# A change to a kernel

A Trainium2 kernel in Tile. Each change is traced through the code before it is run; then its result is given, and at the end why.

## The inputs

From the reference program:

~~~python
D_MODEL = 1024
BATCH = 1
SEQ = 256
DEPTH = 2
RET_HEADS = 4
RET_DK = 64
RET_DV = 128
RET_CHUNK = 128
ROPE_BASE = 10000.0
POOL_GROUPS = 4
POOL_DIM = 128
POOL_WINDOWS = (2, 4, 8, 16)
GDN_HEADS = 4
GDN_DK = 128
GDN_DV = 128
GDN_CONV = 4
GDN_CHUNK = 64
BRANCH_W = 512
N_BRANCH = 3
MOE_GROUPS = 4
MOE_EXPERTS_PER_GROUP = 4
MOE_TOP_K = 2
MOE_HIDDEN = 512
N_EXPERTS = MOE_GROUPS * MOE_EXPERTS_PER_GROUP
DEEPNORM_ALPHA = (2 * DEPTH) ** 0.25
DEEPNORM_BETA = (8 * DEPTH) ** -0.25
LN_EPS = 1e-5
RMS_EPS = 1e-6
IN_SIZES = (RET_HEADS * RET_DK, RET_HEADS * RET_DK, RET_HEADS * RET_DV, RET_HEADS * RET_DV,
            POOL_GROUPS * POOL_DIM,
            GDN_HEADS * GDN_DK, GDN_HEADS * GDN_DK, GDN_HEADS * GDN_DV, GDN_HEADS * GDN_DV,
            GDN_HEADS, GDN_HEADS,
            N_BRANCH * D_MODEL)
IN_COLS = sum(IN_SIZES)
kernel_name = "hybrid_retention_pool_gdn_hiermoe_deepnorm"
~~~

The reference program's inputs, by name, type and shape:

~~~text
x: float32 [1, 256, 1024]
w_in: float32 [2, 1024, 7176]
pool_w: float32 [2, 4, 128, 128]
pool_scale: float32 [2, 512]
conv_w: float32 [2, 4, 1536]
A_log: float32 [2, 4]
dt_bias: float32 [2, 4]
gdn_norm_w: float32 [2, 128]
w_branch: float32 [2, 3, 512, 1024]
w_out: float32 [2, 1024, 1024]
ln1_g: float32 [2, 1024]
ln1_b: float32 [2, 1024]
router_coarse_w: float32 [2, 1024, 4]
router_coarse_b: float32 [2, 4]
router_fine_w: float32 [2, 1024, 16]
router_fine_b: float32 [2, 16]
w_gate: float32 [2, 16, 1024, 512]
w_up: float32 [2, 16, 1024, 512]
w_down: float32 [2, 16, 512, 1024]
ln2_g: float32 [2, 1024]
ln2_b: float32 [2, 1024]
~~~

## The kernel

This version passes the check below. Parts that the changes do not touch are left out, as marked.

~~~python
import math
from contextlib import ExitStack
import numpy as np
import concourse.bass as bass
import concourse.tile as tile
from concourse import mybir
from concourse._compat import with_exitstack
F32 = mybir.dt.float32
F32R = mybir.dt.float32r
I32 = mybir.dt.int32
BF16 = mybir.dt.bfloat16
AF = mybir.ActivationFunctionType
ALU = mybir.AluOpType
AX = mybir.AxisListType
ET = mybir.EngineType
PSUM = bass.MemoryType.PSUM
P = 128
T = 256
D = 1024
# ... lines 20 to 24 left out
SLOTS = 32
NE = 16
BIG = 1e30
COL = {"rqk": 0, "rv": 512, "rg": 1024, "pu": 1536, "gq": 2048, "gk": 2560, "gv": 3072, "gz": 3584,
       "ba": 4096, "gate": 4104}
GROUPS = (0, 2, 1, 3)
# ... lines 31 to 45 left out
def make_consts():
# ... lines 47 to 63 left out
    for w in WINDOWS:
        cnt = np.minimum(t + 1, w)
# ... lines 66 to 84 left out
def trunk(ctx: ExitStack, tc: tile.TileContext, x, w_in, pool_w, pool_scale, conv_w, A_log, dt_bias, gdn_norm_w,
# ... lines 86 to 89 left out
    cpool = ctx.enter_context(tc.tile_pool(name="cpool", bufs=1))
# ... lines 91 to 93 left out
    pg_ = ctx.enter_context(tc.tile_pool(name="pg", bufs=1, space=PSUM))
    uid = [0]
    def mk(shape, tag, dt=F32, bufs=1, pool_=None):
        uid[0] += 1
        return (pool_ or pool).tile(shape, dt, tag=tag, name=f"{tag}_{uid[0]}", bufs=bufs)
    def ps_a():
        return mk([P, 512], "a", bufs=4, pool_=pa)
    turn = [0]
    def ps_t():
        turn[0] += 1
        if turn[0] > 0 and turn[0] % 4 == 0:
            return mk([P, 512], "g", bufs=1, pool_=pg_)
        return mk([P, 512], "t", bufs=3, pool_=pt)
    def ps4():
        return ps_t().rearrange("p (h i) -> p h i", h=4)
    def ps2():
        return ps_t().rearrange("p (h i) -> p h i", h=2)
    def page(tag, dt=F32, bufs=1, n=1024):
        return mk([P, n], tag, dt, bufs)
    def h4(t):
        return t.rearrange("p (h i) -> p h i", h=4)
# ... lines 115 to 117 left out
        if name in dbg:
            nc.gpsimd.dma_start(dbg[name], ap)
    def small(tag, shape, dt=F32, bufs=1):
        return mk(shape, "s_" + tag, dt, bufs)
    xt = cpool.tile([P, 2, D], F32, name="xt")
    cst = cpool.tile([P, DENSE_0], F32, name="cst")
    for b in range(2):
        nc.sync.dma_start(xt[:, b, :], x[0, b * P:(b + 1) * P, :])
        if b == 0:
# ... lines 127 to 132 stand in the diff
            return cst[:, o:o + w]
        if o < DENSE_1:
            return Mb[8][:, o - DENSE_0:o - DENSE_0 + w]
        return Mb[9][:, o - DENSE_1:o - DENSE_1 + w]
    ident, lt, maskd, tri, ones = C("ident"), C("lt"), C("maskd"), C("tri"), C("ones")
    sel8, selr, sel4 = C("sel8"), C("selr"), C("sel4")
    mlev = C("mlev").rearrange("p (l i) -> p l i", l=6)
    iota = C("iota")
    band0 = C("band")[:, 0:1024].rearrange("p (g t) -> p g t", g=4)
    band1 = C("band")[:, 1024:1536].rearrange("p (g t) -> p g t", g=4)
    decay = C("decay").rearrange("p (h t) -> p h t", h=4)
    cosb = C("cos").rearrange("p (b f) -> p b f", b=2)
    sinb = C("sin").rearrange("p (b f) -> p b f", b=2)
# ... lines 146 to 158 left out
    ring = list(R)
    def unit(src, cond=None):
        r = ring.pop(0)
        ring.append(r)
        view = r.rearrange("p (a b) -> p a b", a=src.shape[1])
        if cond is None:
            nc.sync.dma_start(view, src)
        else:
            nc.sync.dma_start(view, src, cond=cond)
        return view
    def rows(ap2):
        return ap2.rearrange("(p k) c -> p k c", p=P)
    def kp(ap2):
        return ap2.rearrange("(k p) c -> p k c", p=P)
    last_pow = [None]
# ... lines 174 to 177 left out
        last_pow[0] = nc.gpsimd.tensor_tensor(r, ve, C("mhalf")[:, 0:n], op=ALU.pow)
        return r
    def layer_norm(b, halves, g_bc, b_bc):
# ... lines 181 to 196 left out
        if b == 0:
            s = slice(512, 1024)
            nc.scalar.activation(xt[:, b, s], halves[1], AF.Identity, bias=nmr, scale=r)
            nc.gpsimd.tensor_mul(xt[:, b, s], xt[:, b, s], g_bc[:, s])
            nc.gpsimd.tensor_add(xt[:, b, s], xt[:, b, s], b_bc[:, s])
    def bcast(t, src, n):
        nc.gpsimd.dma_start(t[:, 0:n], src.to_broadcast([P, n]))
        return t[:, 0:n]
    def transpose_rows(src, b, evac):
        s = src.rearrange("p (c k) -> p k c", k=8)
        for q in range(2):
            p = ps4()
            for j in range(4):
                nc.tensor.transpose(p[:, j, :], s[:, 4 * q + j, :], ident)
            evac(p, slice(4 * q, 4 * q + 4), slice(b * P, (b + 1) * P))
    def split_evac(hi, lo):
        def f(p, ks, ts_):
            nc.scalar.copy(hi[:, ks, ts_], p)
# ... lines 215 to 222 stand in the diff
        return wh, wl
    def mm3(acc, hi, lo, wh, wl, first, last):
        nc.tensor.matmul(acc, hi, wh, start=first, stop=False)
        nc.tensor.matmul(acc, lo, wh, start=False, stop=False)
        nc.tensor.matmul(acc, hi, wl, start=False, stop=last)
    def mh(t):
        return t[:, None, :].to_broadcast([P, 4, P])
    def flat(v):
# ... lines 231 to 238 stand in the diff
            acc = [ps_a(), ps_a()]
            for hf in range(2):
                u = unit(rows(w_in[l])[:, 4 * hf:4 * hf + 4, c0:c0 + 512])
                for q in range(2):
                    wh, wl = split_w(flat(u[:, 2 * q:2 * q + 2, :]))
                    for kk in range(2):
                        k = 4 * hf + 2 * q + kk
                        s = slice(kk * 512, kk * 512 + 512)
                        for b in range(2):
                            mm3(acc[b], xh[:, k, tbs[b]], xl[:, k, tbs[b]], wh[:, s], wl[:, s], k == 0, k == 7)
# ... lines 249 to 255 stand in the diff
                load_prep()
            if ci == 2:
                nc.sync.dma_start(Mb[8][:, 0:DENSE_1 - DENSE_0], consts[:, DENSE_0:DENSE_1])
                nc.sync.dma_start(Mb[9][:, 0:CONST_W - DENSE_1], consts[:, DENSE_1:CONST_W])
            for hp in range(2):
                p = ps2()
                for hh in range(2):
                    h = 2 * hp + hh
                    for b in range(2):
                        nc.tensor.transpose(p[:, hh, tbs[b]], tok[:, b, h * P:(h + 1) * P], ident)
                for hh in range(2):
                    h = 2 * hp + hh
# ... lines 268 to 270 left out
                    nc.scalar.activation(cv[:, h, :], p[:, hh, :], AF.Identity, scale=w(3))
# ... lines 272 to 279 left out
        def sm(tag, shape=None):
# ... lines 281 to 320 left out
        for s, src in ((0, K), (1, Q)):
# ... lines 322 to 330 left out
        for hh in range(2):
# ... lines 332 to 341 left out
        brk, rqs = sm("brk"), sm("rqs")
# ... lines 343 to 350 left out
        pg = ps_t()[:, 0:8]
        nc.tensor.matmul(pg, lt, g.rearrange("p b h -> p (b h)"), start=True, stop=True)
        nc.vector.tensor_copy(gp.rearrange("p b h -> p (b h)"), pg)
        for b in range(2):
            gb = ps4()
# ... lines 356 to 408 left out
        for lev in range(1, 6):
            for b in range(2):
                ul = h4(page("ul", bufs=2, n=512))
# ... lines 412 to 415 left out
                zs = h4(page("zs", bufs=2, n=512))
# ... lines 417 to 440 left out
        for b in range(2):
            po = ps4()
            vn = h4(page("ul", bufs=2, n=512))
            for c in range(2):
# ... lines 445 to 466 left out
                else:
                    last = 64 * c + 63
                    for h in range(4):
                        nc.vector.scalar_tensor_tensor(Sst[:, h, :], Sst[:, h, :], E[:, b, h, last:last + 1],
                                                       p[:, h, :], op0=ALU.mult, op1=ALU.add)
            junk = page("t2", bufs=2, n=512)
            for h in range(4):
                nc.scalar.activation(GO[:, b, h, :], po[:, h, :], AF.Identity, scale=rqs[:, b, h:h + 1])
                nc.scalar.activation(junk[:, 0:P], GO[:, b, h, :], AF.Square, accum_out=oss[:, b, h:h + 1])
        nc.vector.tensor_scalar_mul(oss, oss, 1.0 / P)
        orr = rstd_of(oss.rearrange("p b h -> p (b h)"), 8, RMS_EPS, "orr")
        orr = orr.rearrange("p (b h) -> p b h", b=2)
        dump(f"gdn_o{l}", GO)
        mixed = [None, None]
        def new_y():
            return mk([P, 4, T], "yh", F32R), mk([P, 4, T], "yl", F32R)
        def lift(r, yh, yl):
# ... lines 484 to 490 stand in the diff
                    nc.scalar.activation(gates[b][:, half * 512:half * 512 + 512], acc[b], AF.Sigmoid)
            acc = [[ps_a(), ps_a()], [ps_a(), ps_a()]]
            us = [unit(kp(w_branch[l, r])[:, 2 * hf:2 * hf + 2, :]) for hf in range(2)]
            for half in range(2):
                s = slice(half * 512, half * 512 + 512)
                ws = [split_w(u[:, :, s], 512) for u in us]
                order = [(k, b) for k in range(2) for b in range(2)] + [(k, b) for b in range(2) for k in (2, 3)]
                for k, b in order:
                    wh, wl = ws[k // 2]
                    c = slice(k % 2 * 512, k % 2 * 512 + 512)
                    mm3(acc[b][half], yh[:, k, tbs[b]], yl[:, k, tbs[b]], wh[:, c], wl[:, c], k == 0, k == 3)
                for b in range(2):
                    if first:
                        nc.vector.tensor_tensor(mixed[b][:, s], acc[b][half], gates[b][:, s], op=ALU.mult)
                    else:
                        nc.vector.tensor_tensor(gates[b][:, s], acc[b][half], gates[b][:, s], op=ALU.mult)
                        (nc.gpsimd if r == 0 else nc.vector).tensor_add(mixed[b][:, s], mixed[b][:, s], gates[b][:, s])
        def transpose_y(src, b, yh, yl):
            p = ps4()
            for h in range(4):
                nc.tensor.transpose(p[:, h, :], src[:, h, :], ident)
# ... lines 512 to 518 stand in the diff
        rv = bh4(Mb[7][:, 0:1024])
        for b in range(2):
            nc.scalar.copy(rv[:, b], h4(acc[b]))
        rot = Mb[6][:, 0:1024].rearrange("p (b c) -> p b c", b=2)
        qkT = Mb[6][:, 1024:2048].rearrange("p (j t) -> p j t", j=4)
        for b in range(2):
            src = rtok[:, b, :].rearrange("p (h s f) -> p h s f", h=8, s=2)
            dst = rot[:, b, :].rearrange("p (h s f) -> p h s f", h=8, s=2)
            xc = page("t2", bufs=2, n=512).rearrange("p (h s f) -> p h s f", h=8, s=2)
            xs = page("t2", bufs=2, n=512).rearrange("p (h s f) -> p h s f", h=8, s=2)
            nc.gpsimd.tensor_mul(xc, src, cosb[:, b, None, None, :].to_broadcast([P, 8, 2, 32]))
            nc.gpsimd.tensor_mul(xs, src, sinb[:, b, None, None, :].to_broadcast([P, 8, 2, 32]))
            nc.vector.tensor_sub(dst[:, :, 0, :], xc[:, :, 0, :], xs[:, :, 1, :])
            nc.vector.tensor_add(dst[:, :, 1, :], xs[:, :, 0, :], xc[:, :, 1, :])
            p = ps4()
# ... lines 534 to 538 left out
        for hh in range(2):
# ... lines 540 to 549 left out
        for b in range(2):
# ... lines 551 to 555 left out
            nc.scalar.copy(ro[:, b], p)
# ... lines 557 to 559 left out
        rrs = rstd_of(rmv[:, :, 1], 8, LN_EPS, "rrs")
        acc = proj(COL["rg"])
        sg = bh4(Mb[6][:, 1024:2048])
        for b in range(2):
            nc.scalar.activation(sg[:, b], h4(acc[b]), AF.Silu)
        for b in range(2):
            for h in range(4):
                nc.vector.tensor_scalar(ro[:, b, h, :], ro[:, b, h, :], rmv[:, 4 * b + h, 0:1],
                                        rrs[:, 4 * b + h:4 * b + h + 1], op0=ALU.subtract, op1=ALU.mult)
# ... lines 569 to 578 stand in the diff
        for q in range(2):
            p = ps2()
            for gg in range(2):
                gi = 2 * q + gg
                gs = slice(gi * P, (gi + 1) * P)
                nc.tensor.matmul(p[:, gg, 0:P], pu[:, 0, gs], band0[:, gi, 0:P], start=True, stop=True)
                nc.tensor.matmul(p[:, gg, P:T], pu[:, 0, gs], band0[:, gi, P:T], start=True, stop=False)
                nc.tensor.matmul(p[:, gg, P:T], pu[:, 1, gs], band1[:, gi, :], start=False, stop=True)
            nc.vector.tensor_copy(pT[:, 2 * q:2 * q + 2, :], p)
            p = ps2()
            for gg in range(2):
                gi = 2 * q + gg
                nc.tensor.matmul(p[:, gg, :], pw[:, gi, :], pT[:, gi, :], start=True, stop=True)
            for gg in range(2):
                gi = 2 * q + gg
# ... lines 594 to 598 left out
        yh, yl = new_y()
        for b in range(2):
            transpose_y(ro[:, b], b, yh, yl)
        lift(0, yh, yl)
        acc = proj(COL["gz"])
        nwb = bcast(sm("row", [P, P]), gdn_norm_w[l:l + 1, :], P)
        nwz = Dm
        for b in range(2):
            nc.scalar.activation(nwz[:, b], h4(acc[b]), AF.Silu)
            nc.gpsimd.tensor_mul(nwz[:, b], nwz[:, b], mh(nwb))
            for h in range(4):
                nc.vector.scalar_tensor_tensor(GO[:, b, h, :], GO[:, b, h, :], orr[:, b, h:h + 1], nwz[:, b, h, :],
                                               op0=ALU.mult, op1=ALU.mult)
        yh, yl = new_y()
        for b in range(2):
            transpose_y(GO[:, b], b, yh, yl)
# ... lines 615 to 626 stand in the diff
            ws = [split_w(u[:, kk, :]) for kk in range(2)]
            order = [(kk, b) for kk in range(2) for b in range(2)] if u4 < 3 else [(kk, b) for b in range(2) for kk in range(2)]
            for kk, b in order:
                k = 2 * u4 + kk
                wh, wl = ws[kk]
                for half in range(2):
                    s = slice(half * 512, half * 512 + 512)
                    mm3(acc[b][half], mxh[:, k, tbs[b]], mxl[:, k, tbs[b]], wh[:, s], wl[:, s], k == 0, k == 7)
        for b in range(2):
            for half in range(2):
                s = slice(half * 512, half * 512 + 512)
                nc.vector.scalar_tensor_tensor(xt[:, b, s], xt[:, b, s], ALPHA, acc[b][half], op0=ALU.mult, op1=ALU.add)
            layer_norm(b, [xt[:, b, 0:512], xt[:, b, 512:1024]], lng, lnb)
        dump(f"x1_{l}", xt)
        wr = small("wsm", [P, 8, 32])
        nc.vector.memset(wr, 0.0)
        nc.gpsimd.dma_start(wr[:, :, 0:4], rows(rc_w[l]))
        nc.gpsimd.dma_start(wr[:, :, 4:20], rows(rf_w[l]))
        rbn, rb = small("rbn", [P, 20]), small("rb", [P, 20])
        nc.gpsimd.dma_start(rbn[:, 0:4], rc_b[l:l + 1, :].to_broadcast([P, 4]))
        nc.gpsimd.dma_start(rbn[:, 4:20], rf_b[l:l + 1, :].to_broadcast([P, 16]))
# ... lines 648 to 654 stand in the diff
            transpose_rows(xt[:, b, :], b, ev32)
        p = ps_t()
        for i in range(2):
            for j in range(4):
                k = 4 * i + j
                nc.tensor.matmul(p[32 * j:32 * j + 32, 0:T], wr[:, k, :], xT[:, k, :],
                                 start=i == 0, stop=i == 1, tile_position=(0, 32 * j))
        part = page("zs", bufs=2, n=512)
        nc.vector.tensor_copy(part[:, 0:T], p[:, 0:T])
        plg = ps_t()[:, 0:40].rearrange("p (b c) -> p b c", b=2)
        for b in range(2):
            routed = nc.tensor.matmul(plg[:, b, :], part[:, tbs[b]], selr, start=True, stop=True)
        lg = small("lg", [P, 2, 20])
        nc.vector.tensor_tensor(lg, plg, rb[:, None, :].to_broadcast([P, 2, 20]), op=ALU.add)
        acc = [[ps_a(), ps_a()], [ps_a(), ps_a()]]
        aid = small("row", [P, P])
        nc.gpsimd.tensor_scalar_mul(aid, ident, ALPHA)
        def start_acc(b, after):
            with tc.issue_after(after.ins):
# ... lines 674 to 685 stand in the diff
        other = lg5[:, :, None, :].to_broadcast([P, 10, 4, 4])
        own = lg5[:, :, :, None].to_broadcast([P, 10, 4, 4])
        ge, gt = (page("ul", bufs=2, n=160).rearrange("p (b x) -> p b x", b=2) for _ in range(2))
        beat = small("beat", [P, 2, 5, 4])
        nc.vector.tensor_tensor(ge.rearrange("p b (g e o) -> p (b g) e o", g=5, e=4), other, own, op=ALU.is_ge)
        nc.vector.tensor_tensor(gt.rearrange("p b (g e o) -> p (b g) e o", g=5, e=4), other, own, op=ALU.is_gt)
        nc.vector.tensor_tensor(ge, ge, C("before")[:, None, :].to_broadcast([P, 2, 80]), op=ALU.mult)
        nc.vector.tensor_tensor(ge, ge, gt, op=ALU.max)
        nc.vector.tensor_reduce(beat.rearrange("p b g e -> p (b g e)"),
                                ge.rearrange("p b (x o) -> p (b x) o", o=4), axis=AX.X, op=ALU.add)
        ohg = small("ohg", [P, 2, 4])
        nc.vector.tensor_scalar(ohg, beat[:, :, 0, :], 0.0, None, op0=ALU.is_equal)
        fine = beat[:, :, 1:5, :]
        og = ohg[:, :, :, None].to_broadcast([P, 2, 4, 4])
        sel = small("sel", [P, 2, 4, 4], BF16)
        for b in range(2):
            nc.vector.scalar_tensor_tensor(sel[:, b].rearrange("p e g -> p g e"), fine[:, b], 1.5, og[:, b],
                                           op0=ALU.is_lt, op1=ALU.mult)
        sel = sel.rearrange("p b e g -> p (b e g)")
        pp = ps_t()[:, 0:48]
        nc.tensor.matmul(pp[:, 0:32], trib, sel, start=True, stop=False)
# ... lines 707 to 734 stand in the diff
        e2, w1 = small("e2", [P, 2]), small("w1", [P, 2])
        for b in range(2):
            nc.vector.scalar_tensor_tensor(oh1[:, b], fine[:, b], 0.0, og[:, b], op0=ALU.is_equal, op1=ALU.mult)
            nc.vector.scalar_tensor_tensor(oh2[:, b], fine[:, b], 1.0, og[:, b], op0=ALU.is_equal, op1=ALU.mult)
        nc.vector.tensor_reduce(mx, lg[:, :, 0:4], axis=AX.X, op=ALU.max)
        nc.vector.tensor_sub(dif, oh2, oh1)
        nc.vector.tensor_sub(ce, lg[:, :, 0:4], b4(mx))
        nc.vector.tensor_mul(dif, dif, lg[:, :, 4:20].rearrange("p b (g e) -> p b g e", g=4))
        nc.scalar.activation(ce, ce, AF.Exp)
        nc.vector.tensor_reduce(e2, dif.rearrange("p b g e -> p b (g e)"), axis=AX.X, op=ALU.add)
        nc.vector.tensor_reduce(pg, ce, axis=AX.X, op=ALU.add)
        nc.scalar.activation(e2, e2, AF.Exp)
        nc.vector.reciprocal(pg, pg)
        nc.vector.tensor_scalar_add(w1, e2, 1.0)
        nc.vector.reciprocal(w1, w1)
        nc.vector.tensor_mul(w1, w1, pg)
        nc.vector.tensor_mul(e2, e2, w1)
        comb = small("comb", [P, 2, 4, 4])
        for b in range(2):
            nc.vector.tensor_scalar_mul(oh1[:, b], oh1[:, b], w1[:, b:b + 1])
        for b in range(2):
            nc.vector.scalar_tensor_tensor(comb[:, b].rearrange("p e g -> p g e"), oh2[:, b], e2[:, b:b + 1], oh1[:, b],
# ... lines 757 to 951 stand in the diff
    for b in range(2):
        nc.sync.dma_start(out[0, b * P:(b + 1) * P, :], xt[:, b, :])
_INS = ["x", "w_in", "pool_w", "pool_scale", "conv_w", "A_log", "dt_bias", "gdn_norm_w", "w_branch", "w_out",
        "ln1_g", "ln1_b", "router_coarse_w", "router_coarse_b", "router_fine_w", "router_fine_b",
        "w_gate", "w_up", "w_down", "ln2_g", "ln2_b"]
_OUTS = [((1, T, D), "float32")]
def kernel(**inputs):
    import concourse.bacc as _bacc
    from concourse.bass_utils import run_bass_kernel_spmd as _run
# ... lines 961 to 963 left out
    for name in _INS + ["consts"]:
        a = np.ascontiguousarray(inputs[name])
        arrays[f"in_{name}_dram"] = a
        args.append(nc.dram_tensor(f"in_{name}_dram", a.shape, mybir.dt.from_np(a.dtype), kind="ExternalInput").ap())
    for i, (shape, dtype) in enumerate(_OUTS):
        dt = mybir.dt.from_np(np.dtype(dtype))
        args.append(nc.dram_tensor(f"out_{i}_dram", shape, dt, kind="ExternalOutput").ap())
# ... lines 971 to 974 left out
~~~

## The check

Each version is built for the chip and then run in the instruction-level simulator with its race detector on. The run must end, and the outputs must be finite and agree with the reference within bounds. A version can fail by a data race, a semaphore race, a deadlock, NaN or inf, wrong values, a read of memory that it has not written, or a refusal by the build. The simulator fills memory that was never written with NaN and refuses most reads of bytes that still belong to an earlier tile. Tile gives a tile its slot at its first write; tiles of one tag take their slots in the order in which the code first writes them, while other ready work may be reordered; a deadlock over slots is found when the kernel is built.

## Change 1, to the kernel above

~~~diff
--- before.py
+++ after.py
@@ -127,6 +127,14 @@
             nc.sync.dma_start(cst[:, 0:FIRST_W], consts[:, 0:FIRST_W])
     R = [mk([P, 2048], f"R{i}") for i in range(5)]
     Mb = [mk([P, 2048], f"M{i}") for i in range(10)]
+    T16 = mk([P, 2048], "T16")
+    toks = [T16[:, 0:1024], T16[:, 1024:2048]]
+    whs, wls = [], []
+    def nxt(slots):
+        slots.append(slots.pop(0))
+        return slots[-1]
+    def slots(dt):
+        return [mk([P, 2048], n, dt) for n in ("X1", "X2", "W0", "W1")]
     def C(name):
         o, w = CONST[name]
         if o < DENSE_0:
@@ -215,8 +223,8 @@
             nc.vector.tensor_sub(lo[:, ks, ts_], p, hi[:, ks, ts_])
         return f
     def split_w(src, n=None):
-        wh = mk([P, 1024], "wh", F32R, 3)
-        wl = mk([P, 1024], "wl", F32R, 2)
+        wh = nxt(whs)
+        wl = nxt(wls)
         h, lo = (wh, wl) if n is None else (w.rearrange("p (k n) -> p k n", n=n) for w in (wh, wl))
         nc.scalar.copy(h, src)
         nc.vector.tensor_sub(lo, src, h)
@@ -231,8 +239,10 @@
         return v.rearrange("p a b -> p (a b)")
     tbs = [slice(0, P), slice(P, T)]
     for l in range(DEPTH):
-        xh = mk([P, 8, T], "xh", F32R)
-        xl = mk([P, 8, T], "xl", F32R)
+        X1, X2, W0, W1 = slots(F32R)
+        whs[:] = [W0[:, 0:1024], W0[:, 1024:2048], mk([P, 1024], "W2", F32R)]
+        wls[:] = [W1[:, 0:1024], W1[:, 1024:2048]]
+        xh, xl = (t.rearrange("p (k t) -> p k t", k=8) for t in (X1, X2))
         for b in range(2):
             transpose_rows(xt[:, b, :], b, split_evac(xh, xl))
         def proj(c0):
@@ -249,7 +259,7 @@
             return acc
         def gdn_conv(which, ci, cv):
             acc = proj(COL[which])
-            tok = page("tok", bufs=2).rearrange("p (b c) -> p b c", b=2)
+            tok = nxt(toks).rearrange("p (b c) -> p b c", b=2)
             for b in range(2):
                 nc.scalar.copy(tok[:, b, :], acc[b])
             if l == 0 and ci == 1:
@@ -484,7 +494,7 @@
             first = mixed[0] is None
             if first:
                 mixed[:] = [page(f"mix{b}") for b in range(2)]
-            gates = [page("tok", bufs=2) for b in range(2)]
+            gates = [nxt(toks) for b in range(2)]
             for half in range(2):
                 acc = proj(COL["gate"] + r * 1024 + half * 512)
                 for b in range(2):
@@ -512,7 +522,7 @@
             nc.scalar.copy(yh[:, :, tbs[b]], p)
             nc.vector.tensor_sub(yl[:, :, tbs[b]], p, yh[:, :, tbs[b]])
         acc = proj(COL["rqk"])
-        rtok = page("tok", bufs=2).rearrange("p (b c) -> p b c", b=2)
+        rtok = nxt(toks).rearrange("p (b c) -> p b c", b=2)
         for b in range(2):
             nc.scalar.copy(rtok[:, b, :], acc[b])
         acc = proj(COL["rv"])
@@ -569,10 +579,10 @@
             nc.gpsimd.tensor_mul(ro[:, b], ro[:, b], sg[:, b])
         dump(f"ret{l}", ro)
         acc = proj(COL["pu"])
-        pu = page("tok", bufs=2).rearrange("p (b c) -> p b c", b=2)
+        pu = nxt(toks).rearrange("p (b c) -> p b c", b=2)
         for b in range(2):
             nc.scalar.copy(pu[:, b, :], acc[b])
-        pw = h4(page("t2", bufs=2, n=512))
+        pw = h4(Mb[7][:, 0:512])
         nc.gpsimd.dma_start(pw, pool_w[l].rearrange("g c d -> c g d"))
         pT = sc0
         yh, yl = new_y()
@@ -615,12 +625,11 @@
         lift(2, yh, yl)
         for b in range(2):
             dump(f"mixed{l}_{b}", mixed[b])
-        mxh = mk([P, 8, T], "xh", F32R)
-        mxl = mk([P, 8, T], "xl", F32R)
+        mxh, mxl = xh, xl
         for b in range(2):
             transpose_rows(mixed[b], b, split_evac(mxh, mxl))
-        lng = bcast(page("tok", bufs=2), ln1_g[l:l + 1, :], D)
-        lnb = bcast(page("tok", bufs=2), ln1_b[l:l + 1, :], D)
+        lng = bcast(nxt(toks), ln1_g[l:l + 1, :], D)
+        lnb = bcast(nxt(toks), ln1_b[l:l + 1, :], D)
         acc = [[ps_a(), ps_a()], [ps_a(), ps_a()]]
         for u4 in range(4):
             u = unit(rows(w_out[l])[:, 2 * u4:2 * u4 + 2, :])
@@ -648,7 +657,8 @@
         for at, g in enumerate(GROUPS):
             nc.gpsimd.tensor_copy(rb[:, at:at + 1], rbn[:, g:g + 1])
             nc.gpsimd.tensor_copy(rb[:, 4 + 4 * at:8 + 4 * at], rbn[:, 4 + 4 * g:8 + 4 * g])
-        xT = mk([P, 8, T], "xh")
+        X1, X2, W0, W1 = slots(F32)
+        xT = X1.rearrange("p (k t) -> p k t", k=8)
         def ev32(p, ks, ts_):
             nc.scalar.copy(xT[:, ks, ts_], p)
         for b in range(2):
@@ -674,12 +684,6 @@
                 for half in range(2):
                     nc.tensor.matmul(acc[b][half], aid, xt[:, b, half * 512:half * 512 + 512], start=True, stop=False)
         start_acc(0, routed)
-        xth = [mk([P, D], "wh", F32R, 3) for b in range(2)]
-        xtl = [mk([P, D], "wl", F32R, 2) for b in range(2)]
-        for b in range(2):
-            nc.scalar.copy(xth[b], xt[:, b, :])
-            with tc.issue_after(last_pow[0].ins):
-                nc.gpsimd.tensor_sub(xtl[b], xt[:, b, :], xth[b])
         def b4(t):
             return t[:, :, None].to_broadcast([P, 2, 4])
         lg5 = lg.rearrange("p b (g e) -> p (b g) e", g=5)
@@ -707,28 +711,36 @@
         nc.tensor.matmul(pp[:, 16:32], onesb, sel[:, 0:16], start=False, stop=True)
         nc.tensor.matmul(pp[:, 32:48], onesb, sel[:, 0:16], start=True, stop=False)
         counted = nc.tensor.matmul(pp[:, 32:48], onesb, sel[:, 16:32], start=False, stop=True)
-        start_acc(1, counted)
         pos = small("pos", [P, 2, 16])
         nc.vector.scalar_tensor_tensor(pos.rearrange("p b e -> p (b e)"), pp[:, 0:32], 1.0, sel, op0=ALU.add, op1=ALU.mult)
-        G = mk([P, 2, NE, SLOTS], "wh", F32R, 3)
-        for b in range(2):
-            nc.vector.tensor_tensor(G[:, b], pos[:, b, :, None].to_broadcast([P, NE, SLOTS]),
-                                    iota[:, None, 0:SLOTS].to_broadcast([P, NE, SLOTS]), op=ALU.is_equal)
+        G2 = page("t2", bufs=2, n=512).rearrange("p (i b e s) -> p i b e s", i=2, b=2, e=4)
+        def quad_slots(q):
+            G = G2[:, q % 2]
+            for b in range(2):
+                nc.vector.tensor_tensor(G[:, b], pos[:, b, 4 * q:4 * q + 4, None].to_broadcast([P, 4, SLOTS]),
+                                        iota[:, None, 0:SLOTS].to_broadcast([P, 4, SLOTS]), op=ALU.is_equal)
+            return [G[:, b].rearrange("p e s -> p (e s)") for b in range(2)]
+        xks = [xt[:, b, :].rearrange("p (c k) -> p k c", k=8) for b in range(2)]
+        xgs = [X1[:, 1024 * i:1024 * i + 1024].rearrange("p (k s) -> p k s", k=8) for i in range(2)]
+        def gather(dst, picks, ks, turns):
+            p = ps_t()
+            width = dst.shape[2]
+            view = p[:, 0:len(ks) * width].rearrange("p (k s) -> p k s", s=width)
+            for i, k in enumerate(ks):
+                for b in range(2):
+                    done = nc.tensor.matmul(view[:, i, :], xks[b][:, k, :], picks[b], start=b == 0, stop=b == 1)
+            if turns % 2:
+                nc.vector.tensor_copy(dst[:, ks[0]:ks[-1] + 1, :], view)
+            else:
+                nc.scalar.copy(dst[:, ks[0]:ks[-1] + 1, :], view)
+            return done
+        Gq = quad_slots(0)
         cnt = small("cnt", [P, 16], I32)
         nc.vector.tensor_copy(cnt, pp[:, 32:48])
-        turn[0] += 1
-        xg = [mk([P, 4, NE * SLOTS], "xl"), mk([P, 4, NE * SLOTS], "xh")]
-        for k in range(8):
-            p = ps_t()
-            for b in range(2):
-                for i, xx in enumerate((xth[b], xtl[b])):
-                    nc.tensor.matmul(p, xx.rearrange("p (c k) -> p k c", k=8)[:, k, :],
-                                     G[:, b].rearrange("p e s -> p (e s)"), start=b + i == 0, stop=b + i == 2)
-            if k % 2:
-                nc.scalar.copy(xg[k // 4][:, k % 4, :], p)
-            else:
-                nc.vector.tensor_copy(xg[k // 4][:, k % 4, :], p)
-        scratch = page("t2", bufs=2, n=128)
+        for i in range(4):
+            done = gather(xgs[0], Gq, [2 * i, 2 * i + 1], i)
+        start_acc(1, done)
+        scratch = page("zs", bufs=2, n=512)[:, 0:128]
         oh1, oh2, dif = (scratch[:, 32 * i:32 * i + 32].rearrange("p (b g e) -> p b g e", b=2, g=4)
                          for i in range(3))
         mx, ce, pg = small("mx", [P, 2]), small("ce", [P, 2, 4]), small("pg", [P, 2])
@@ -757,195 +769,216 @@
                                            op0=ALU.mult, op1=ALU.add)
         comb = comb.rearrange("p b e g -> p b (e g)")
         dump(f"comb{l}", comb)
-        def scatter(gT, ys, halves=(0, 1), last=False):
+        spv = nc.values_load_multi_w_load_instructions(cnt[0:1, :], engines=[ET.SP], min_val=0, max_val=T)[1]
+        dense_ring = list(ring)
+        ring[:] = [Mb[i] for i in (0, 1, 2, 3, 4, 8, 7, 9, 6, 5)] + ring + [W0, W1, X2, T16]
+        held = len(ring)
+        units = []
+        def expert_unit(i):
+            e, j = divmod(i, 6)
+            we_ = GROUPS[e % 4] * 4 + e // 4
+            if j < 4:
+                src = rows((w_up if j % 2 else w_gate)[l, we_])[:, 4 * (j // 2):4 * (j // 2) + 4, :]
+            else:
+                src = kp(w_down[l, we_])[:, 2 * (j - 4):2 * (j - 4) + 2, :]
+            units.append(unit(src, spv[e] > 0 if i >= held else None))
+        def fetch(upto):
+            while len(units) < min(upto, 6 * NE):
+                expert_unit(len(units))
+        hhs = [page("ul", bufs=2, n=512) for _ in range(2)]
+        y = page("mix0")
+        for t in hhs:
+            nc.gpsimd.memset(t, 0.0)
+        nc.gpsimd.memset(y, 0.0)
+        gu = mk([P, 512], "g", bufs=1, pool_=pg_)
+        turn[0] = -100000
+        def weigh(hi, lo, src, w):
+            nc.scalar.activation(hi, src, AF.Identity, scale=w)
+            nc.vector.scalar_tensor_tensor(lo, src, w, hi, op0=ALU.mult, op1=ALU.subtract)
+        def picks(e, base, rep, n):
+            gg = small("wsm", [P, 2, rep, n])
             for b in range(2):
-                for half in halves:
-                    for i, yy in enumerate(ys):
-                        nc.tensor.matmul(acc[b][half], gT[:, tbs[b]], yy[:, half * 512:half * 512 + 512], start=False,
-                                         stop=last and i == 1)
-        gwT = mk([P, 4, T], "tok", F32R, 2)
-        wq = small("wq", [P, 4])
-        flat_G = [G[:, b].rearrange("p e s -> p (e s)").bitcast(F32) for b in range(2)]
-        def slot_rows(after):
-            with tc.issue_after(after.ins):
-                for q in range(4):
-                    p = ps_t()
-                    for b in range(2):
-                        nc.tensor.transpose(p[:, tbs[b]], flat_G[b][:, q * P:(q + 1) * P], ident)
-                    nc.scalar.copy(gwT[:, q, :], p[:, 0:T])
-        def slot_weights(after):
-            p = ps_t()[:, 0:16].rearrange("p (q e) -> p q e", q=4)
-            with tc.issue_after(after.ins):
-                for q in range(4):
-                    for b in range(2):
-                        nc.tensor.matmul(p[:, q, :], flat_G[b][:, q * P:(q + 1) * P], comb[:, b, 4 * q:4 * q + 4],
-                                         start=b == 0, stop=b == 1)
-            w4 = scratch[:, 96:112].rearrange("p (q e) -> p q e", q=4)
-            nc.vector.tensor_tensor(w4, p, C("quad")[:, None, :].to_broadcast([P, 4, 4]), op=ALU.mult)
-            nc.vector.tensor_reduce(wq, w4, axis=AX.X, op=ALU.add)
-        def picks(e, base, tag):
-            gg = page(tag, bufs=2, n=256).rearrange("p (b s) -> p b s", b=2)
-            for b in range(2):
-                nc.vector.tensor_scalar(gg[:, b, :], iota, float(base), pos[:, b, e:e + 1], op0=ALU.add, op1=ALU.is_equal)
-            return gg
-        def widen(gg, wg, wu, ho, split):
-            if split:
-                xo = [mk([P, 8, P], "yh", F32R), mk([P, 8, P], "yl", F32R)]
-            else:
-                xo = [mk([P, 8, P], "yh")]
-            for q in range(2):
-                p = ps4()
-                for j in range(4):
-                    for b in range(2):
-                        nc.tensor.matmul(p[:, j, :], xt[:, b, :].rearrange("p (c k) -> p k c", k=8)[:, 4 * q + j, :],
-                                         gg[:, b, :], start=b == 0, stop=b == 1)
-                nc.scalar.copy(xo[0][:, 4 * q:4 * q + 4, :], p)
-                if split:
-                    nc.vector.tensor_sub(xo[1][:, 4 * q:4 * q + 4, :], p, xo[0][:, 4 * q:4 * q + 4, :])
-            pr = ps_t(), ps_t()
-            for p, w in zip(pr, (wg, wu)):
-                for hf in range(2):
-                    for q in range(2):
-                        if split:
-                            wh, wl = split_w(flat(w[hf][:, 2 * q:2 * q + 2, :]))
-                        for kk in range(2):
-                            k = 4 * hf + 2 * q + kk
-                            s = slice(kk * 512, kk * 512 + 512)
-                            if split:
-                                mm3(p, xo[0][:, k, :], xo[1][:, k, :], wh[:, s], wl[:, s], k == 0, k == 7)
-                            else:
-                                nc.tensor.matmul(p, xo[0][:, k, :], w[hf][:, 2 * q + kk, :], start=k == 0, stop=k == 7)
-            nc.scalar.activation(ho, pr[0], AF.Silu)
-            nc.vector.tensor_mul(ho, ho, pr[1])
-        def narrow(e, gg, wd, ho, split):
-            goT = mk([P, T], "s_wsm", F32R)
+                nc.vector.tensor_scalar(gg[:, b], iota[:, None, 0:n].to_broadcast([P, rep, n]), float(base),
+                                        pos[:, b, e:e + 1], op0=ALU.add, op1=ALU.is_equal)
+            return [gg[:, b, 0, :] for b in range(2)], [gg[:, b].rearrange("p r s -> p (r s)") for b in range(2)]
+        def slot_turn(e, gg, goT):
             wo = small("wo", [P, 1])
             p = ps_t()
             for b in range(2):
-                nc.tensor.transpose(p[:, tbs[b]], gg[:, b, :], ident)
+                nc.tensor.transpose(p[:, tbs[b]], gg[b], ident)
             for b in range(2):
-                nc.tensor.matmul(p[:, T:T + 1], gg[:, b, :], comb[:, b, e:e + 1], start=b == 0, stop=b == 1)
-            nc.scalar.copy(goT, p[:, 0:T])
-            nc.scalar.copy(wo, p[:, T:T + 1])
+                nc.tensor.matmul(p[:, T:T + 1], gg[b], comb[:, b, e:e + 1], start=b == 0, stop=b == 1)
+            nc.vector.tensor_copy(goT, p[:, 0:T])
+            nc.vector.tensor_copy(wo, p[:, T:T + 1])
+            return wo
+        def overflow_64(e, base):
+            u = units[6 * e:6 * e + 6]
+            gg, twice = picks(e, base, 2, 64)
+            buf = page("yh", n=768)
+            xo = buf[:, 0:512].rearrange("p (k s) -> p k s", k=8)
+            hoT = buf[:, 512:768].rearrange("p (k s) -> p k s", k=4)
+            goT = mk([P, 512], "t2", F32R, 2)[:, 0:T]
+            for i in range(2):
+                gather(xo, gg, list(range(4 * i, 4 * i + 4)), i)
+            p = ps_t()
+            for k in range(8):
+                for j in range(2):
+                    nc.tensor.matmul(p[64 * j:64 * j + 64, :], xo[:, k, :], u[j + 2 * (k // 4)][:, k % 4, :],
+                                     start=k == 0, stop=k == 7, tile_position=(0, 64 * j))
+            ho = page("yl", n=512)
+            nc.scalar.activation(ho[64:128, :], p[0:64, :], AF.Silu)
+            nc.vector.tensor_mul(ho[64:128, :], ho[64:128, :], p[64:128, :])
+            wo = slot_turn(e, twice, goT)
+            p = ps_t()
+            for k in range(4):
+                nc.tensor.transpose(p[:, 64 * k:64 * k + 64], ho[64:128, k * P:(k + 1) * P], ident[64:128, 64:128])
+            nc.scalar.copy(hoT, p[:, 0:T].rearrange("p (k s) -> p k s", k=4))
+            p = ps_t()
+            for k in range(4):
+                for j in range(2):
+                    nc.tensor.matmul(p[64 * j:64 * j + 64, :], hoT[:, k, :], u[4 + k // 2][:, k % 2, 512 * j:512 * j + 512],
+                                     start=k == 0, stop=k == 3, tile_position=(0, 64 * j))
+            yo = mk([P, 2, 512], "mix1", F32R)
+            weigh(yo[:, 0, :], yo[:, 1, :], p, wo)
+            for i in range(2):
+                for b in range(2):
+                    for j in range(2):
+                        r = slice(64 * j, 64 * j + 64)
+                        nc.tensor.matmul(acc[b][j], goT[r, tbs[b]], yo[r, i, :], start=False, stop=False)
+        def overflow_128(e, base):
+            u = units[6 * e:6 * e + 6]
+            gg, once = picks(e, base, 1, P)
+            xo = page("yh").rearrange("p (k s) -> p k s", k=8)
+            for i in range(2):
+                gather(xo, gg, list(range(4 * i, 4 * i + 4)), i)
+            pr = ps_t(), ps_t()
+            for j, p in enumerate(pr):
+                for k in range(8):
+                    nc.tensor.matmul(p, xo[:, k, :], u[j + 2 * (k // 4)][:, k % 4, :], start=k == 0, stop=k == 7)
+            ho = page("yl", n=512)
+            nc.scalar.activation(ho, pr[0], AF.Silu)
+            nc.vector.tensor_mul(ho, ho, pr[1])
+            goT = mk([P, 512], "t2", F32R, 2)[:, 0:T]
+            wo = slot_turn(e, once, goT)
             p = ps4()
             for k in range(4):
                 nc.tensor.transpose(p[:, k, :], ho[:, k * P:(k + 1) * P], ident)
-            if split:
-                hoT = [mk([P, 4, P], "zs", F32R, 2), mk([P, 4, P], "ul", F32R, 2)]
-                nc.scalar.copy(hoT[0], p)
-                nc.vector.tensor_sub(hoT[1], p, hoT[0])
-            else:
-                hoT = [h4(page("zs", bufs=2, n=512))]
-                nc.scalar.copy(hoT[0], p)
-            yo = mk([P, D], "yh", F32R), mk([P, D], "yl", F32R)
-            py = ps_t(), ps_t()
-            for k in range(4):
-                wk = wd[k // 2][:, k % 2, :]
-                if split:
-                    wh, wl = split_w(wk)
-                for half in range(2):
-                    s = slice(half * 512, half * 512 + 512)
-                    if split:
-                        mm3(py[half], hoT[0][:, k, :], hoT[1][:, k, :], wh[:, s], wl[:, s], k == 0, k == 3)
-                    else:
-                        nc.tensor.matmul(py[half], hoT[0][:, k, :], wk[:, s], start=k == 0, stop=k == 3)
+            hoT = h4(page("zs", bufs=2, n=512))
+            nc.scalar.copy(hoT, p)
+            hi, lo = mk([P, D], "mix1", F32R), mk([P, D], "yl", F32R)
             for half in range(2):
                 s = slice(half * 512, half * 512 + 512)
-                weigh(yo, py[half], wo, s)
-                scatter(goT, yo, (half,))
-        def weigh(ys, src, w, s):
-            nc.scalar.activation(ys[0][:, s], src, AF.Identity, scale=w)
-            nc.vector.scalar_tensor_tensor(ys[1][:, s], src, w, ys[0][:, s], op0=ALU.mult, op1=ALU.subtract)
-        ring[:] = [Mb[i] for i in (0, 1, 2, 3, 4, 8, 7, 9, 6, 5)] + ring
-        spv = nc.values_load_multi_w_load_instructions(cnt[0:1, :], engines=[ET.SP], min_val=0, max_val=T)[1]
-        def fetch(e):
-            we_ = GROUPS[e % 4] * 4 + e // 4
-            srcs = []
-            for i in range(2):
-                srcs += [rows(w_gate[l, we_])[:, 4 * i:4 * i + 4, :], rows(w_up[l, we_])[:, 4 * i:4 * i + 4, :]]
-            for i in range(2):
-                srcs.append(kp(w_down[l, we_])[:, 2 * i:2 * i + 2, :])
-            us = [unit(src, spv[e] > 0 if 6 * e + i >= len(ring) else None) for i, src in enumerate(srcs)]
-            return us[0:4:2], us[1:4:2], us[4:6]
-        def gate_up(e, half, w, p):
-            es = slice(e * SLOTS, (e + 1) * SLOTS)
-            for k in range(4 * half, 4 * half + 4):
+                p = ps_t()
+                for k in range(4):
+                    nc.tensor.matmul(p, hoT[:, k, :], u[4 + k // 2][:, k % 2, s], start=k == 0, stop=k == 3)
+                weigh(hi[:, s], lo[:, s], p, wo)
+                for yy in (hi, lo):
+                    for b in range(2):
+                        nc.tensor.matmul(acc[b][half], goT[:, tbs[b]], yy[:, s], start=False, stop=False)
+        def gate_up(e):
+            xg = xgs[e // 4 % 2]
+            es = slice(e % 4 * SLOTS, (e % 4 + 1) * SLOTS)
+            p, hh = gu, hhs[e % 2]
+            for k in range(8):
                 for j in range(4):
                     c = (j % 2) * 256
-                    done = nc.tensor.matmul(p[32 * j:32 * j + 32, 0:256], xg[k // 4][:, k % 4, es],
-                                     w[j // 2][half][:, k % 4, c:c + 256], start=k == 0, stop=k == 7,
+                    nc.tensor.matmul(p[32 * j:32 * j + 32, 0:256], xg[:, k, es],
+                                     units[6 * e + j // 2 + 2 * (k // 4)][:, k % 4, c:c + 256], start=k == 0, stop=k == 7,
                                      tile_position=(0, 32 * j))
-            return done
-        def scatter_quad(q, last=False):
-            ys = mk([P, D], "mix1", F32R), mk([P, D], "yl", F32R)
-            for half in range(2):
-                s = slice(half * 512, half * 512 + 512)
-                weigh(ys, y[:, s], wq[:, q:q + 1], s)
-                scatter(gwT[:, q, :], ys, (half,), last)
-        w = fetch(0)
-        gu = mk([P, 512], "g", bufs=1, pool_=pg_).rearrange("p (i c) -> p i c", i=2)
-        turn[0] = -1000
-        p = gu[:, 0]
-        gate_up(0, 0, w, p)
-        for e in range(NE):
-            done = gate_up(e, 1, w, p)
-            if e % 4 == 0:
-                if e:
-                    scatter_quad(e // 4 - 1)
-                y = page("mix0")
-            hh = page("ul", bufs=2, n=512)
             nc.scalar.activation(hh[64:128, 0:256], p[0:64, 0:256], AF.Silu)
             nc.vector.tensor_mul(hh[64:128, 256:512], hh[64:128, 0:256], p[64:128, 0:256])
-            if e == 0:
-                slot_rows(done)
-                slot_weights(done)
-            with tc.issue_after(done.ins):
-                n = nc.values_load(cnt[0:1, e:e + 1], engines=[ET.PE, ET.DVE, ET.Activation], min_val=0, max_val=T,
-                                   skip_runtime_bounds_check_because="a count of tokens, at most T")
-            gg = picks(e, SLOTS, "t2")
-            ho, ho_more = page("mix1", n=512), page("ul", bufs=2, n=512)
-            with tc.If(n > SLOTS):
-                with tc.If(n > SLOTS + P):
-                    widen(picks(e, SLOTS + P, "zs"), w[0], w[1], ho_more, False)
-                widen(gg, w[0], w[1], ho, True)
-            if e + 1 < NE:
-                w_next = fetch(e + 1)
-                p_next = gu[:, (e + 1) % 2]
-                gate_up(e + 1, 0, w_next, p_next)
+        def turned(e):
+            hh = hhs[e % 2]
             p = ps_t()[:, 0:128].rearrange("p (c s) -> p c s", c=2)
             for c in range(2):
                 nc.tensor.transpose(p[:, c, :], hh[64:128, 256 + c * P:256 + (c + 1) * P], ident[64:128, 64:128])
             hT = small("hT", [P, 2, 2, SLOTS])
             nc.vector.tensor_copy(hT, p.rearrange("p c (f s) -> p f c s", f=2))
+            return hT
+        def down(e, hT):
             p = ps_t()
             for k in range(4):
                 for j in range(4):
                     nc.tensor.matmul(p[32 * j:32 * j + 32, 0:256], hT[:, k // 2, k % 2, :],
-                                     w[2][k // 2][:, k % 2, 256 * j:256 * j + 256], start=k == 0, stop=k == 3,
+                                     units[6 * e + 4 + k // 2][:, k % 2, 256 * j:256 * j + 256], start=k == 0, stop=k == 3,
                                      tile_position=(0, 32 * j))
             ys = slice(32 * (e % 4), 32 * (e % 4) + 32)
-            if e % 4 < 3:
-                y4 = page("zs", bufs=2, n=256)
-                nc.scalar.copy(y4, p[:, 0:256])
             for j in range(4):
-                dst, rs = y[ys, 256 * j:256 * j + 256], slice(32 * j, 32 * j + 32)
-                if e % 4 < 3:
-                    nc.gpsimd.tensor_copy(dst, y4[rs, :])
-                elif j % 2:
-                    nc.vector.tensor_copy(dst, p[rs, 0:256])
+                dst, src = y[ys, 256 * j:256 * j + 256], p[32 * j:32 * j + 32, 0:256]
+                if j % 2:
+                    nc.vector.tensor_copy(dst, src)
                 else:
-                    nc.scalar.copy(dst, p[rs, 0:256])
-            with tc.If(n > SLOTS):
-                with tc.If(n > SLOTS + P):
-                    narrow(e, picks(e, SLOTS + P, "zs"), w[2], ho_more, False)
-                narrow(e, gg, w[2], ho, True)
-            if e + 1 < NE:
-                w, p = w_next, p_next
-        scatter_quad(NE // 4 - 1, True)
+                    nc.scalar.copy(dst, src)
+        def slot_rows(G, q):
+            p = ps_t()
+            for b in range(2):
+                nc.tensor.transpose(p[:, tbs[b]], G[b], ident)
+            for b in range(2):
+                nc.tensor.matmul(p[:, T:T + 4], G[b], comb[:, b, 4 * q:4 * q + 4], start=b == 0, stop=b == 1)
+            gT = mk([P, 512], "zs", F32R, 2)[:, 0:T]
+            nc.scalar.copy(gT, p[:, 0:T])
+            wq, w4 = small(("mx", "pg")[q % 2], [P, 1]), small("ce", [P, 4])
+            nc.vector.tensor_tensor(w4, p[:, T:T + 4], C("quad"), op=ALU.mult)
+            nc.vector.tensor_reduce(wq, w4, axis=AX.X, op=ALU.add)
+            return gT, wq
+        def scatter(gT, wq, last=False):
+            hi, lo = mk([P, D], "mix1", F32R), mk([P, D], "yl", F32R)
+            for half in range(2):
+                s = slice(half * 512, half * 512 + 512)
+                weigh(hi[:, s], lo[:, s], y[:, s], wq)
+                for i, yy in enumerate((hi, lo)):
+                    for b in range(2):
+                        nc.tensor.matmul(acc[b][half], gT[:, tbs[b]], yy[:, s], start=False, stop=last and i == 1)
+        fetch(held)
+        ahead = small("brk", [P, 1])
+        nc.scalar.activation(ahead, comb[:, 0, 0:1], AF.Silu)
+        ns = {}
+        rowsq = {}
+        Gs = {0: Gq}
+        for e in range(NE):
+            q = e // 4
+            ns[e] = nc.values_load(cnt[0:1, e:e + 1], engines=[ET.PE, ET.DVE, ET.Activation], min_val=0, max_val=T,
+                                   skip_runtime_bounds_check_because="a count of tokens, at most T")
+            with tc.If(ns[e] > 0):
+                with tc.If(ns[e] > SLOTS) as more:
+                    with tc.If(ns[e] > SLOTS + 64) as most:
+                        overflow_128(e, SLOTS)
+                        gate_up(e)
+                    with most.Else():
+                        overflow_64(e, SLOTS)
+                        gate_up(e)
+                    with tc.If(ns[e] > SLOTS + P):
+                        overflow_64(e, SLOTS + P)
+                        with tc.If(ns[e] > SLOTS + P + 64):
+                            overflow_64(e, SLOTS + P + 64)
+                with more.Else():
+                    gate_up(e)
+            if e:
+                hT = turned(e - 1)
+            if e % 4 == 1 and q < 3:
+                Gs[q + 1] = quad_slots(q + 1)
+            if q < 3:
+                ks = ([], [0, 1], [2, 3, 4], [5, 6, 7])[e % 4]
+                if ks:
+                    gather(xgs[(q + 1) % 2], Gs[q + 1], ks, e)
+            if e % 4 == 2:
+                rowsq[q] = slot_rows(Gs[q], q)
+            if e % 4 == 1 and q:
+                scatter(*rowsq[q - 1])
+            if e:
+                with tc.If(ns[e - 1] > 0):
+                    down(e - 1, hT)
+            fetch(6 * e + 4 + held)
+        hT = turned(NE - 1)
+        with tc.If(ns[NE - 1] > 0):
+            down(NE - 1, hT)
+        scatter(*rowsq[3], True)
         turn[0] = 0
+        gb = ring[0]
         ring[:] = [r for r in ring if any(r is x_ for x_ in R)]
-        lng = bcast(page("tok", bufs=2), ln2_g[l:l + 1, :], D)
-        lnb = bcast(page("yh"), ln2_b[l:l + 1, :], D)
+        lng, lnb = gb[:, 0:1024], gb[:, 1024:2048]
+        nc.sync.dma_start(lng, ln2_g[l:l + 1, :].to_broadcast([P, D]))
+        nc.sync.dma_start(lnb, ln2_b[l:l + 1, :].to_broadcast([P, D]))
         for b in range(2):
             layer_norm(b, acc[b], lng, lnb)
         dump(f"x2_{l}", xt)
~~~

### Trace

1. The hunks, in order.
   - (a) Adds `T16`, `toks`, `whs`, `wls`, `nxt` and `slots`, with tags X1, X2, W0, W1.
   - (b) `split_w` takes rotated views.
   - (c) `xh`/`xl` become X1/X2, and W2 is added.
   - (d) The "tok" pages ahead of the expert loop become halves of `T16`.
   - (e) `pw` moves to `Mb[7][:, 0:512]`.
   - (f) `mxh, mxl = xh, xl`.
   - (g) `xT` is a view of an F32 X1.
   - (h) `xth`/`xtl` go away.
   - (i) `G` becomes quad-wise `G2` (tag t2), with `gather` and `xgs`.
   - (j) The expert loop is rewritten: 19-slot ring, skipped experts, If/Else overflow, one `gu` bank, late scatter.
   - (k) ln2 rows load into `ring[0]`.

2. Space. Removed: xh 8, xl 8, wh 3×4, wl 2×4, tok 2×4 = 44 KiB. Added: T16 8, X1/X2/W0/W1 32, W2 4 = 44 KiB. Other tags: `picks` needs 2·2·64 or 2·128 = 256 words, the old `wr` size. yh, yl and mix1 stay at 1024 words, t2 and zs at 512. No growth.

3. `nxt` and `split_w`. `slots.append(slots.pop(0))` returns the rotated view: three wh, two wl. `lift` holds two pairs at once, which both lists cover. Each half is written whole by `nc.scalar.copy(h, src)` and `tensor_sub` before any matmul. Overlap tracking on W0/W1 orders rewrites behind earlier matmuls. `gates` takes both toks; `lng`/`lnb` take both likewise.

4. Retagging within a layer. X1 is F32R for `xh`, then F32 for `xT`. Could the F32 tile wait for a later user? The F32R X1/X2/W0/W1 tiles are last read by the `w_out` matmuls, all earlier in code. `whs` still names the old tiles, but no `split_w` follows until the next layer resets it. Order is satisfiable.

5. `pw` in Mb[7]: `rv` there is last read in the retention part, so the DMA waits on those reads. Does `sc0` or another pool-phase buffer lie in the same columns? Its binding is left out; nothing printed places it there.

6. `gather`. `view` is len(ks)·width: 2·128, 3·128, 4·64 or 4·128, never above 512 words. Each k has `start=b == 0, stop=b == 1` and completes before the next start. The Trainium skill's PSUM page says a start clears written bits, not data, across the bank; completed groups survive. `xks` uses "(c k)" with k fastest, matching `rows` weights.

7. `xgs` and `G2` by hand. Before the loop, quad 0 fills `xgs[0]` in four turns. e=1 makes G half 1 and gathers k 0,1; e=2 k 2-4; e=3 k 5-7, into `xgs[1]`, read from e=4. e=5 rewrites G half 0, whose last reader is `slot_rows(Gs[0], 0)` at e=2, and `xgs[0]`, last read by `gate_up(3)`. At e=13, q=3 and nothing is gathered. All k are written before `gate_up` reads them.

8. Ring. Slots: 10 Mb + 5 R + 4 = 19. `fetch(19)` loads units 0..18 unconditionally. After iteration e, `fetch(6e+23)` overwrites units up to 6e+3: gate and up of e, just used, and down of e-1, just done. At e=0, units 19..22 overwrite 0..3. Units 4,5 survive until `down(0)` at e=1. `gate_up(e+1)` needs at most 6e+9. At e=15 the count caps at 96. `spv[e] > 0` skips loads only where all readers sit in `tc.If(ns[e] > 0)`.

9. Constants under the larger ring. `fetch(held)` overwrites Mb[8] and Mb[9] at once, while `C("quad")` is read at e=2. Where does "quad" lie? The old loop read it after `fetch(0)`, which filled Mb[0..4] and Mb[8], but before `fetch(1)` reached Mb[9]. So the old order rules out Mb[8], not Mb[9]. The CONST table is left out. "iota" and "ident" are read throughout the old loop, so they are in `cst`. This remains a risk with no printed failure.

10. Skipped experts. `hhs` and `y` are memset to 0 on GpSimd, both SBUF. For an empty expert, `turned` reads zeros or an earlier expert's finite values, and `down` is skipped. Its rows of `y` are zero or an older quad's; `wq` for empty slots is 0 and the `gT` rows are 0. No NaN arises.

11. Scatter order with one `y`. Quad 0 is completed by `down(3)` at e=4. At e=5 the code calls `scatter(*rowsq[0])` before `down(4)` rewrites y[0:32]. At the end `scatter(*rowsq[3], True)` follows `down(15)`. `wq` alternates tags mx and pg; `gT` holds one zs slot from e=2 to e=5, leaving the other for `hoT`. `scratch` is last read for comb. `G2` holds one t2 slot until `slot_rows` at e=14, `goT` takes the other. No slot cycle appears.

12. `overflow_64`. Output rows 64j use position (0, 64j); units u[0], u[2] are gate, u[1], u[3] up. `ho[64:128]` is written before the transposes read it. `twice` duplicates 64 slots, so `wo` and `goT` have 128 valid rows, matching `yo`. The final matmuls use row tile j only into `acc[b][j]`. Could two row tiles meet in one bank, which the skill's PSUM page warns of? j selects the bank as well as the row tile, so they do not here; `scatter` uses all rows.

13. Slot ranges: n in 33..96 uses base 32 with 64; up to 160, `overflow_128`; above 160, base 160; above 224, base 224 reaching 288 > 256. Complete. All instructions in the Ifs are on PE, DVE and ACT, the engines that load `ns[e]`; Else directly follows its If.

14. PSUM. acc uses four a tiles; `gu` takes g, and `turn[0] = -100000` keeps `ps_t` on t. `overflow_128` holds `pr` (two t) and releases them through Silu and mul before further demand beyond three. In `gate_up`, Silu and mul read `gu` before the next expert's matmuls, ordered by Tile. In `overflow_128`, `ho` and `lo` share yl: `ho` ends at the transposes, before `lo` is written.

15. ln2 rows: 96 mod 19 = 1, so `ring[0]` is Mb[1], last used by unit 77 (expert 12, down), done at e=13. The SP DMA has no cast.

16. Forecast. No certain fault was met. The riskiest accesses are the ring refill, closed by `fetch(6 * e + 4 + held)` matching finished units exactly, and the single `y`, closed by `scatter` standing ahead of `down(e - 1)`. The unseen placement of "quad", and of the buffers beside `pw`, leaves some doubt. A pass is expected.

Verdict before the run: it passes the check (chance of passing: 73 in 100).

### Result

The version deadlocked.

~~~text
DeadlockException: Deadlock detected!
Tile t2_288_2572 (needed by I-2524, BassTileConditionalBlock from kernel.py::942) is waiting for a slot of tag 't2' of pool 'pool' (bufs=2); only 1 of that tag's slots is held (by t2_263_2287), but this control-flow block can't start until as many are free as its body uses.
Tile s_row_1439_12335 (needed by I-12336, InstTensorScalarPtr from kernel.py::681) is waiting for a slot of tag 's_row' of pool 'pool' (bufs=1); all of that tag's slots are held by s_row_1390_11864.
If the tiles on a line above must be live at the same time, raise bufs= for their tag or give some of them another tag.
  line 1004, in kernel: with tile.TileContext(nc) as tc:
~~~

## Trying a fix

In the first line of the message, `t2_288_2572` waits and `t2_263_2287` holds. Counting the `mk` calls from `G2`, `G2` is number 263 and the `goT` of `overflow_128` for expert 0, 25 calls later, is 288. The body of `tc.If(ns[e] > 0)` contains four `goT` tiles of tag t2, so it asks for both slots before it starts. `G2` keeps one until `slot_rows` at e = 14, which follows the block. The change's `goT` lines set this off. The `s_row` line is likely a consequence: `aid` of layer 1 waits for a row whose readers stand behind the blocked loop. A repair must take `goT` off t2. zs would fail likewise beside `gT` and `hoT`. Tag s_wsm serves, because `slot_turn` reads the picks last before it writes `goT`.

~~~diff
--- before.py
+++ after.py
@@ -818,5 +818,5 @@
             xo = buf[:, 0:512].rearrange("p (k s) -> p k s", k=8)
             hoT = buf[:, 512:768].rearrange("p (k s) -> p k s", k=4)
-            goT = mk([P, 512], "t2", F32R, 2)[:, 0:T]
+            goT = mk([P, T], "s_wsm", F32R)
             for i in range(2):
                 gather(xo, gg, list(range(4 * i, 4 * i + 4)), i)
@@ -859,5 +859,5 @@
             nc.scalar.activation(ho, pr[0], AF.Silu)
             nc.vector.tensor_mul(ho, ho, pr[1])
-            goT = mk([P, 512], "t2", F32R, 2)[:, 0:T]
+            goT = mk([P, T], "s_wsm", F32R)
             wo = slot_turn(e, once, goT)
             p = ps4()
~~~

The block then asks for no t2 slot, so `G2` may stay live. `goT` needs 256 words, the size s_wsm already has, and its first write follows the last read of the picks through PSUM. The body needs one zs slot, for `hoT`, beside the one that `gT` may hold. No space is added. What could still fail is a fault hidden behind the deadlock, chiefly the left-out placement of "quad" or of the buffers beside `pw`. Chance of passing: 77 in 100.

The patched version passed the check.

The run confirms that taking `goT` off t2 lets the build and the check finish; the patched version was not run on a chip. This cures the fault. In exchange, the next block of picks in `s_wsm` must wait for the last read of `goT`. The try said that a repair must take `goT` off t2, which is too strict: moving the long-lived `G2` to a tag with a free slot would also leave both t2 slots to the block. That way was not run. That `s_row` was a consequence fits, since its lines were not edited.

## Why change 1 failed

The rule comes from the message: a control-flow block "can't start until as many are free as its body uses". It counts the tiles of the whole traced body, up to `bufs`, even where they could follow one another in one slot at run time.

Before the change, no body of an If drew on t2. `goT` already stood in `s_wsm`, the picks in t2 were made ahead of the Ifs, and `G` stood in "wh".

On a chip. The build stops while the instructions are being ordered, so no program exists and nothing reaches a chip.

The trace in hindsight. Step 11 went wrong: "`G2` holds one t2 slot until `slot_rows` at e=14, `goT` takes the other. No slot cycle appears." It found the long-lived holder and its last reader correctly. It then let the inner `goT` tiles take the one free slot in turn, as they would outside a conditional, and never counted those in the body. The printed lines give that count: `mk([P, 512], "t2", F32R, 2)` in both helpers, with `overflow_64` called three times and `overflow_128` once under one `tc.If`.

The same step passed `zs`, and there the count agrees: one `hoT` per body beside one held `gT`. Step 13 checked the nested Ifs for engines and slot ranges but not for tags. The doubts that step 16 left, over "quad" and the buffers beside `pw`, did not show as failures in the run of the patched version.

To carry over. When a change puts tile allocations inside a conditional, or keeps a tile live across one in a tag that its body uses, count per tag every tile that the whole body traces, all branches included, up to `bufs`. Compare that with the slots left free when the block is to start.
